# Spacer tensors added among the SBUF operand buffers for the split activations and weights

A Trainium2 kernel in raw Bass, reviewed for correctness before it was run.

## The reference

~~~python
import math
import jax, jax.numpy as jnp
from jax import lax
import numpy as np
D_MODEL = 1024
BATCH = 1
SEQ = 512
DEPTH = 2
CHUNK = 64
HEAD_DIM = 64
ROPE_THETA = 10000.0
EPS = 1e-6
NEG = -1e30
SWA_WINDOW = 128
SWA_CHUNKS = SWA_WINDOW // CHUNK
SWA_Q_HEADS = 8
SWA_KV_HEADS = 2
SWA_GROUP = SWA_Q_HEADS // SWA_KV_HEADS
SWA_WIDTH = SWA_Q_HEADS * HEAD_DIM
SWA_KV_WIDTH = SWA_KV_HEADS * HEAD_DIM
SSM_WIDTH = 256
SSM_GROUP_CH = 16
SSM_GROUPS = SSM_WIDTH // SSM_GROUP_CH
SSM_STATE = 64
SSM_DT_MIN = 1e-3
SSM_DT_MAX = 1e-1
FOX_HEADS = 4
FOX_WIDTH = FOX_HEADS * HEAD_DIM
FOX_BLOCK = 128
MIX_WIDTH = SWA_WIDTH + SSM_WIDTH + FOX_WIDTH
D_FF = 2816
IN_SIZES = (SWA_WIDTH, SWA_KV_WIDTH, SWA_KV_WIDTH, SSM_WIDTH, FOX_WIDTH, FOX_WIDTH, FOX_WIDTH, FOX_HEADS)
IN_WIDTH = sum(IN_SIZES)
IN_SPLITS = tuple(int(s) for s in np.cumsum(IN_SIZES)[:-1])
MIX_SPLITS = (SWA_WIDTH, SWA_WIDTH + SSM_WIDTH)
kernel_name = "hymba_swa_s5_fox_macaron_trunk"
def rms_norm(x, g):
    xf = x.astype(jnp.float32)
    y = xf * lax.rsqrt(jnp.mean(xf * xf, axis=-1, keepdims=True) + EPS)
    return (y * g.astype(jnp.float32)).astype(x.dtype)
def swiglu(x, w_gate, w_up, w_down):
    return (jax.nn.silu(x @ w_gate) * (x @ w_up)) @ w_down
def rope_tables(seq):
    pos = jnp.arange(seq, dtype=jnp.float32)
    inv = ROPE_THETA ** (-jnp.arange(0, HEAD_DIM, 2, dtype=jnp.float32) / HEAD_DIM)
    ang = pos[:, None] * inv[None, :]
    return jnp.cos(ang), jnp.sin(ang)
def apply_rope(x, cos, sin):
    xf = x.astype(jnp.float32)
    x1, x2 = jnp.split(xf, 2, axis=-1)
    c = cos[None, :, None, :]
    s = sin[None, :, None, :]
    return jnp.concatenate([x1 * c - x2 * s, x2 * c + x1 * s], axis=-1).astype(x.dtype)
def shift_chunks(t, o):
    if o == 0:
        return t
    return jnp.concatenate([jnp.zeros_like(t[:, :o]), t[:, :-o]], axis=1)
def swa_sink_attention(q, k, v, sinks, cos, sin):
    bsz, seq = q.shape[0], q.shape[1]
    nc = seq // CHUNK
    q = apply_rope(q.reshape(bsz, seq, SWA_Q_HEADS, HEAD_DIM), cos, sin)
    k = apply_rope(k.reshape(bsz, seq, SWA_KV_HEADS, HEAD_DIM), cos, sin)
    q = q.reshape(bsz, nc, CHUNK, SWA_KV_HEADS, SWA_GROUP, HEAD_DIM)
    kc = k.reshape(bsz, nc, CHUNK, SWA_KV_HEADS, HEAD_DIM)
    vc = v.reshape(bsz, nc, CHUNK, SWA_KV_HEADS, HEAD_DIM)
    offsets = range(SWA_CHUNKS - 1, -1, -1)
    kb = jnp.concatenate([shift_chunks(kc, o) for o in offsets], axis=2)
    vb = jnp.concatenate([shift_chunks(vc, o) for o in offsets], axis=2)
    key_off = jnp.repeat(jnp.arange(SWA_CHUNKS - 1, -1, -1), CHUNK)
    valid = (jnp.arange(nc)[:, None] - key_off[None, :]) >= 0
    s = jnp.einsum('bnqhgd,bnkhd->bnhgqk', q, kb).astype(jnp.float32) * (HEAD_DIM ** -0.5)
    s = jnp.where(valid[None, :, None, None, None, :], s, NEG)
    sink = jnp.broadcast_to(
        sinks.astype(jnp.float32).reshape(1, 1, SWA_KV_HEADS, SWA_GROUP, 1, 1), s.shape[:-1] + (1,))
    p = jax.nn.softmax(jnp.concatenate([s, sink], axis=-1), axis=-1)[..., :-1]
    o = jnp.einsum('bnhgqk,bnkhd->bnqhgd', p.astype(vb.dtype), vb)
    return o.reshape(bsz, seq, SWA_WIDTH)
def _complex_affine_combine(e1, e2):
    a1r, a1i, b1r, b1i = e1
    a2r, a2i, b2r, b2i = e2
    ar = a2r * a1r - a2i * a1i
    ai = a2r * a1i + a2i * a1r
    br = a2r * b1r - a2i * b1i + b2r
    bi = a2r * b1i + a2i * b1r + b2i
    return (ar, ai, br, bi)
def s5_mixer(u, lam_re, lam_im, log_dt, b_re, b_im, c_re, c_im, d_skip, glu_w, glu_b):
    bsz, seq = u.shape[0], u.shape[1]
    f32 = jnp.float32
    uf = u.astype(f32).reshape(bsz, seq, SSM_GROUPS, SSM_GROUP_CH)
    lr = jnp.minimum(lam_re.astype(f32), -1e-4)
    li = lam_im.astype(f32)
    dt = jnp.exp(log_dt.astype(f32))[:, None]
    mag = jnp.exp(lr * dt)
    ab_re = mag * jnp.cos(li * dt)
    ab_im = mag * jnp.sin(li * dt)
    den = lr * lr + li * li
    nr = ab_re - 1.0
    ni = ab_im
    z_re = (nr * lr + ni * li) / den
    z_im = (ni * lr - nr * li) / den
    br, bi = b_re.astype(f32), b_im.astype(f32)
    bb_re = z_re[..., None] * br - z_im[..., None] * bi
    bb_im = z_re[..., None] * bi + z_im[..., None] * br
    bu_re = jnp.einsum('gpc,bsgc->bsgp', bb_re, uf)
    bu_im = jnp.einsum('gpc,bsgc->bsgp', bb_im, uf)
    a_re = jnp.broadcast_to(ab_re, bu_re.shape)
    a_im = jnp.broadcast_to(ab_im, bu_im.shape)
    _, _, h_re, h_im = lax.associative_scan(_complex_affine_combine, (a_re, a_im, bu_re, bu_im), axis=1)
    y = (jnp.einsum('gcp,bsgp->bsgc', c_re.astype(f32), h_re)
         - jnp.einsum('gcp,bsgp->bsgc', c_im.astype(f32), h_im))
    y = y.reshape(bsz, seq, SSM_WIDTH) + d_skip.astype(f32) * uf.reshape(bsz, seq, SSM_WIDTH)
    y = jax.nn.gelu(y)
    y = y * jax.nn.sigmoid(y @ glu_w.astype(f32) + glu_b.astype(f32))
    return y.astype(u.dtype)
def fox_attention(q, k, v, f_logit, f_bias):
    bsz, seq = q.shape[0], q.shape[1]
    nb = seq // FOX_BLOCK
    q = q.reshape(bsz, seq, FOX_HEADS, HEAD_DIM)
    k = k.reshape(bsz, seq, FOX_HEADS, HEAD_DIM)
    v = v.reshape(bsz, seq, FOX_HEADS, HEAD_DIM)
    logf = jax.nn.log_sigmoid(f_logit.astype(jnp.float32) + f_bias.astype(jnp.float32))
    cum = jnp.cumsum(logf, axis=1)
    cum_k = cum.transpose(0, 2, 1)
    qb = q.reshape(bsz, nb, FOX_BLOCK, FOX_HEADS, HEAD_DIM).transpose(1, 0, 2, 3, 4)
    cb = cum.reshape(bsz, nb, FOX_BLOCK, FOX_HEADS).transpose(1, 0, 3, 2)
    key_pos = jnp.arange(seq)
    scale = HEAD_DIM ** -0.5
    def block(args):
        q_blk, c_blk, i = args
        s = jnp.einsum('bqhd,bkhd->bhqk', q_blk, k).astype(jnp.float32) * scale
        s = s + c_blk[..., None] - cum_k[:, :, None, :]
        q_pos = i * FOX_BLOCK + jnp.arange(FOX_BLOCK)
        s = jnp.where(key_pos[None, :] <= q_pos[:, None], s, NEG)
        p = jax.nn.softmax(s, axis=-1).astype(v.dtype)
        return jnp.einsum('bhqk,bkhd->bqhd', p, v)
    out = lax.map(block, (qb, cb, jnp.arange(nb)))
    return out.transpose(1, 0, 2, 3, 4).reshape(bsz, seq, FOX_WIDTH)
def hybrid_mixer(u, w_in, swa_sinks, lam_re, lam_im, log_dt, b_re, b_im, c_re, c_im,
                 d_skip, glu_w, glu_b, fox_f_bias, mix_gain, w_out, cos, sin):
    proj = u @ w_in
    qa, ka, va, us, qc, kc, vc, fc = jnp.split(proj, IN_SPLITS, axis=-1)
    ya = swa_sink_attention(qa, ka, va, swa_sinks, cos, sin)
    yb = s5_mixer(us, lam_re, lam_im, log_dt, b_re, b_im, c_re, c_im, d_skip, glu_w, glu_b)
    yc = fox_attention(qc, kc, vc, fc, fox_f_bias)
    ga, gb, gc = jnp.split(mix_gain, MIX_SPLITS, axis=-1)
    y = jnp.concatenate([rms_norm(ya, ga), rms_norm(yb, gb), rms_norm(yc, gc)], axis=-1)
    return y @ w_out
def setup_inputs(seed: int = 0) -> dict:
    key = jax.random.key(seed)
    ks = jax.random.split(key, 24)
    f32 = jnp.float32
    def nrm(k, shape, scale):
        return jax.random.normal(k, shape, f32) * scale
    x = nrm(ks[0], (BATCH, SEQ, D_MODEL), 1.0)
    norm_gains = 1.0 + nrm(ks[1], (DEPTH, 6, D_MODEL), 0.02)
    ffn1_gate = nrm(ks[2], (DEPTH, D_MODEL, D_FF), D_MODEL ** -0.5)
    ffn1_up = nrm(ks[3], (DEPTH, D_MODEL, D_FF), D_MODEL ** -0.5)
    ffn1_down = nrm(ks[4], (DEPTH, D_FF, D_MODEL), D_FF ** -0.5)
    w_in = nrm(ks[5], (DEPTH, D_MODEL, IN_WIDTH), D_MODEL ** -0.5)
    swa_sinks = nrm(ks[6], (DEPTH, SWA_Q_HEADS), 0.5)
    ssm_lambda_re = -0.5 + nrm(ks[7], (DEPTH, SSM_GROUPS, SSM_STATE), 0.01)
    ssm_lambda_im = (math.pi * jnp.arange(SSM_STATE, dtype=f32)
                     + nrm(ks[8], (DEPTH, SSM_GROUPS, SSM_STATE), 0.01))
    ssm_log_dt = jax.random.uniform(ks[9], (DEPTH, SSM_GROUPS), f32,
                                    math.log(SSM_DT_MIN), math.log(SSM_DT_MAX))
    ssm_b_re = nrm(ks[10], (DEPTH, SSM_GROUPS, SSM_STATE, SSM_GROUP_CH), (2 * SSM_GROUP_CH) ** -0.5)
    ssm_b_im = nrm(ks[11], (DEPTH, SSM_GROUPS, SSM_STATE, SSM_GROUP_CH), (2 * SSM_GROUP_CH) ** -0.5)
    ssm_c_re = nrm(ks[12], (DEPTH, SSM_GROUPS, SSM_GROUP_CH, SSM_STATE), (2 * SSM_STATE) ** -0.5)
    ssm_c_im = nrm(ks[13], (DEPTH, SSM_GROUPS, SSM_GROUP_CH, SSM_STATE), (2 * SSM_STATE) ** -0.5)
    ssm_d = nrm(ks[14], (DEPTH, SSM_WIDTH), 1.0)
    ssm_glu_w = nrm(ks[15], (DEPTH, SSM_WIDTH, SSM_WIDTH), SSM_WIDTH ** -0.5)
    ssm_glu_b = nrm(ks[16], (DEPTH, SSM_WIDTH), 0.01)
    fox_f_bias = jax.random.uniform(ks[17], (DEPTH, FOX_HEADS), f32, 1.0, 5.0)
    mix_norm_gain = 1.0 + nrm(ks[18], (DEPTH, MIX_WIDTH), 0.02)
    w_out = nrm(ks[19], (DEPTH, MIX_WIDTH, D_MODEL), MIX_WIDTH ** -0.5)
    ffn2_gate = nrm(ks[20], (DEPTH, D_MODEL, D_FF), D_MODEL ** -0.5)
    ffn2_up = nrm(ks[21], (DEPTH, D_MODEL, D_FF), D_MODEL ** -0.5)
    ffn2_down = nrm(ks[22], (DEPTH, D_FF, D_MODEL), D_FF ** -0.5)
    return {"x": x, "norm_gains": norm_gains, "ffn1_gate": ffn1_gate, "ffn1_up": ffn1_up,
            "ffn1_down": ffn1_down, "w_in": w_in, "swa_sinks": swa_sinks,
            "ssm_lambda_re": ssm_lambda_re, "ssm_lambda_im": ssm_lambda_im, "ssm_log_dt": ssm_log_dt,
            "ssm_b_re": ssm_b_re, "ssm_b_im": ssm_b_im, "ssm_c_re": ssm_c_re, "ssm_c_im": ssm_c_im,
            "ssm_d": ssm_d, "ssm_glu_w": ssm_glu_w, "ssm_glu_b": ssm_glu_b, "fox_f_bias": fox_f_bias,
            "mix_norm_gain": mix_norm_gain, "w_out": w_out, "ffn2_gate": ffn2_gate,
            "ffn2_up": ffn2_up, "ffn2_down": ffn2_down}
def reference(x, norm_gains, ffn1_gate, ffn1_up, ffn1_down, w_in, swa_sinks,
              ssm_lambda_re, ssm_lambda_im, ssm_log_dt, ssm_b_re, ssm_b_im, ssm_c_re, ssm_c_im,
              ssm_d, ssm_glu_w, ssm_glu_b, fox_f_bias, mix_norm_gain, w_out,
              ffn2_gate, ffn2_up, ffn2_down):
    cos, sin = rope_tables(x.shape[1])
    h = x
    for l in range(DEPTH):
        g = norm_gains[l]
        h = h + 0.5 * rms_norm(swiglu(rms_norm(h, g[0]), ffn1_gate[l], ffn1_up[l], ffn1_down[l]), g[1])
        m = hybrid_mixer(rms_norm(h, g[2]), w_in[l], swa_sinks[l], ssm_lambda_re[l], ssm_lambda_im[l],
                         ssm_log_dt[l], ssm_b_re[l], ssm_b_im[l], ssm_c_re[l], ssm_c_im[l], ssm_d[l],
                         ssm_glu_w[l], ssm_glu_b[l], fox_f_bias[l], mix_norm_gain[l], w_out[l], cos, sin)
        h = h + rms_norm(m, g[3])
        h = h + 0.5 * rms_norm(swiglu(rms_norm(h, g[4]), ffn2_gate[l], ffn2_up[l], ffn2_down[l]), g[5])
    return h
_drawn_inputs = setup_inputs
def setup_inputs(seed=0):
    import zlib
    import numpy as np
    out = dict(_drawn_inputs(seed))
    spreads = {}
    factors = {'swa_sinks': 8.0,
     'ssm_lambda_re': 8.0,
     'ssm_b_re': 2.68,
     'ssm_c_re': 2.684,
     'ssm_c_im': 2.671,
     'ssm_glu_b': 8.0,
     'mix_norm_gain': 2.872}
    for name, (base, spread) in spreads.items():
        noise = np.random.default_rng([zlib.crc32(name.encode()), seed]).standard_normal(out[name].shape)
        drawn = base * np.exp(spread * noise) if base else spread * noise
        out[name] = __import__('jax').numpy.asarray(drawn.astype(out[name].dtype))
    for name, factor in factors.items():
        out[name] = (out[name] * factor).astype(out[name].dtype)
    return out
~~~

## The kernel before

This version passed the check below.

Parts that the change does not touch are left out, as marked.

~~~python
from contextlib import ExitStack
import numpy as np
import concourse.bass as bass
from concourse import mybir
F32 = mybir.dt.float32
F32R = mybir.dt.float32r
BF16 = mybir.dt.bfloat16
I32 = mybir.dt.int32
ALU = mybir.AluOpType
ACT = mybir.ActivationFunctionType
AX = mybir.AxisListType
P = 128
SEQ = 512
D_MODEL = 1024
DEPTH = 2
N_MLOAD = 2
D_FF = 2816
KD = D_MODEL // P
KF = D_FF // P
KH = KF // 2
TOK = SEQ // P
HD = 64
SWA_HEADS, FOX_HEADS = 8, 4
SWA_PAIRS, FOX_PAIRS = SWA_HEADS // 2, FOX_HEADS // 2
QA0, KA0, VA0, US0, QC0, KC0, VC0, FC0, IN_W = 0, 512, 640, 768, 1024, 1280, 1536, 1792, 1796
STATES = 64
ST = 16 * STATES // P
EPS = 1e-6
NEG = -1e30
SCALE = HD ** -0.5
LAG_N, LAG_T, LAG_PV = 2, 3, 4
PROBS = 3
CL = 8
NCH = SEQ // CL
GROUPS = 16
H_FREE = 13
STEPS = 6
STEP_UNIT = {12: 0, 18: 1, 19: 2, 20: 3, 21: 4, 23: 5}
POWER_AT = 12
SET_J = 8
FIRST = (((0,), (0, 1, 2)), ((1,), (0, 1, 2)), ((2,), (0, 1, 2)), ((0, 1, 2), (3,)), ((3,), (0, 1, 2, 3)),
         ((4,), (0, 1, 2, 3)), ((5,), (0, 1, 2, 3)), ((6, 7), (0,)), ((6, 7), (1,)), ((6, 7), (2,)), ((6, 7), (3,)))
FIRST0 = (((0,), (0,)), ((0,), (1,)), ((1,), (0, 1)), ((0, 1), (2,)), ((2,), (0, 1, 2)), ((3,), (0, 1, 2)),
          ((0, 1, 2, 3), (3,)), ((4,), (0, 1, 2, 3)), ((5,), (0, 1, 2, 3)),
          ((6, 7), (0,)), ((6, 7), (1,)), ((6, 7), (2,)), ((6, 7), (3,)))
X_TURN = {3: 4, 4: 5, 5: 6, 8: 7}
P_TURN = 6
GELU_C = float(np.sqrt(2.0 / np.pi))
RAW_SLOTS, SPLIT_SLOTS = 4, 2
N_GU, N_DOWN, N_IN, N_OUT = 2 * KF, 2 * KD, 16, KD
U_GU1 = 0
U_DOWN1 = U_GU1 + N_GU
U_IN = U_DOWN1 + N_DOWN
U_OUT = U_IN + N_IN
U_GU2 = U_OUT + N_OUT
U_DOWN2 = U_GU2 + N_GU
U_LAYER = U_DOWN2 + N_DOWN
STAGE_UNIT = (U_GU1, U_IN, U_GU2)
STAGE_X = (0, 1, 3)
STAGE_GAIN = (0, 2, 4)
X_SIG, X_QA, X_ROT = 2, 3, 4
assert all(u % RAW_SLOTS == 0 for u in (U_DOWN1, U_IN, U_OUT, U_GU2, U_DOWN2, U_LAYER))
COLS = [("us0", US0), ("us1", US0 + P), ("fc", IN_W - P), ("ka", KA0), ("va", VA0),
        ("qa0", QA0), ("qa1", QA0 + P), ("qa2", QA0 + 2 * P), ("qa3", QA0 + 3 * P),
        ("vc0", VC0), ("kc0", KC0), ("qc0", QC0), ("kc1", KC0 + P), ("vc1", VC0 + P), ("qc1", QC0 + P)]
TILE = {name: m for m, (name, _) in enumerate(COLS)}
N_COLS = len(COLS)
N_AHEAD = TILE["vc0"]
IN_BANK0 = (0, 6, 8)
IN_BANK1 = (1, 7) + tuple(range(N_AHEAD, N_COLS))
CUM0 = 96
ITEMS = [("swa", j, None, i, list(range(max(0, i - 1), i + 1))) for j in range(SWA_PAIRS) for i in range(TOK)]
ITEMS += [("fox", j, 2 * j + a, i, list(range(i + 1))) for j in range(FOX_HEADS // 2) for i in range(TOK) for a in range(2)]
N_ITEMS = len(ITEMS)
N_PAIRS = SWA_PAIRS + FOX_PAIRS
def units_of(m):
    return (m, 1) if m < TILE["fc"] else (m, 2) if m == TILE["fc"] else (m + 1, 1)
def bank_of(m):
    if m in IN_BANK0:
        return 0, IN_BANK0.index(m)
    if m in IN_BANK1:
        return 1, IN_BANK1.index(m)
    return {2: 2, 3: 3, 4: 5, 5: 6}[m], None
def gu_slot(u):
    return (0, X_SIG, 1, X_QA)[u] if u < 4 else u % 2
def in_slot(u):
    return (0, X_SIG, X_QA, X_QA, 1)[u] if u < 5 else (u + 1) % 2
def down_slot(i):
    return i % 2
def out_slot(i):
    return (1, 0, X_ROT, X_QA)[i] if i < 4 else i % 2
def out_bank(d):
    return (6, 1, 2, 3, 4, 5, 2, 3)[d]
def gu_pair(f):
    return f if f < 4 else f % 2
def ahead(s, i):
    pi = s % 3
    half = pi == 1 and i in (2, 3)
    slot = in_slot(i) if pi == 1 else gu_slot(i)
    since = ((2, 4, 3, 4, 5, 5, 2) if pi == 1 else (2, 4, 3, 4, 4, 3))[i]
    return (s // 3) * U_LAYER + STAGE_UNIT[pi] + i, slot, KD // 2 * (half and i == 3), KD // 2 if half and i == 2 else KD, since
def third(s):
    return (2, 3) if s % 3 == 1 else (2,)
def fourth(s):
    return 4 if s % 3 == 1 else 3
def by_rows(n):
    return ROWS_FROM <= n < SWA_PAIRS * TOK
def last_item(pr):
    return (pr + 1) * TOK if pr < SWA_PAIRS else SWA_PAIRS * TOK + (pr - SWA_PAIRS + 1) * 2 * TOK
K_ID, K_CAUSAL, K_SWA, K_COS, K_SIN = 0, 128, 256, 512, 1024
K_ALL = 1536
R_GAIN, R_MIX, R_GLUB = 0, 96, 112
R_A = 116
R_LRE, R_LIM, R_LDT = 0, 16, 32
R_B, R_C = 48, 68
def constants():
    t = np.zeros((P, K_ALL), np.float32)
    q = np.arange(P)[:, None]
    k = np.arange(P)[None, :]
    t[:, K_ID:K_ID + P] = np.eye(P, dtype=np.float32)
    t[:, K_CAUSAL:K_CAUSAL + P] = np.where(k <= q, 0.0, NEG)
    t[:, K_SWA:K_SWA + P] = np.where((q < 64) & (k >= 64), 0.0, NEG)
    t[:, K_SWA + P:K_SWA + 2 * P] = np.where((q < 64) & (k >= 64), NEG, 0.0)
    inv = (np.float32(10000.0) ** (-np.arange(0, HD, 2, dtype=np.float32) / np.float32(HD))).astype(np.float32)
    ang = np.arange(SEQ, dtype=np.float32)[:, None] * inv[None, :]
    row = np.arange(P)
    t[:, K_COS:K_COS + SEQ] = np.cos(ang).T[row % 32]
    sign = np.where(row % 64 < 32, -1.0, 1.0).astype(np.float32)[:, None]
    t[:, K_SIN:K_SIN + SEQ] = np.sin(ang).T[row % 32] * sign
    return t
def build(nc, x, norm_gains, ffn1_gate, ffn1_up, ffn1_down, w_in, swa_sinks, lam_re, lam_im, log_dt,
          b_re, b_im, c_re, c_im, d_skip, glu_w, glu_b, fox_f_bias, mix_gain, w_out,
          ffn2_gate, ffn2_up, ffn2_down, const, out):
    ssm_v = nc.dram_tensor("ssm_v", (DEPTH, P, 4, SEQ), F32, kind="Internal").ap()
    ssm_c = nc.dram_tensor("ssm_c", (DEPTH, P, 4 * SEQ), F32, kind="Internal").ap()
    ssm_t = nc.dram_tensor("ssm_t", (DEPTH, P, GROUPS, P), F32, kind="Internal").ap()
    mix_u = nc.dram_tensor("mix_u", (DEPTH, 2, P, SEQ), F32, kind="Internal").ap()
    mix_y = nc.dram_tensor("mix_y", (DEPTH, 2, P, SEQ), F32, kind="Internal").ap()
    with ExitStack() as ctx:
        def sb(name, shape, dt=F32):
            return ctx.enter_context(nc.sbuf_tensor(name, shape, dt))
        def sem(name):
            return ctx.enter_context(nc.semaphore(name))
        hT = sb("hT", [P, KD, SEQ])
        with ExitStack() as alias:
            hrow = alias.enter_context(nc.sbuf_tensor("hrow", [P, KD, SEQ], F32))
        xl = sb("xl", [P, KD, SEQ], F32R)
        with ExitStack() as alias:
            yF = alias.enter_context(nc.sbuf_tensor("yF", [P, KD, SEQ], F32))
        xh = sb("xh", [P, KD, SEQ], F32R)
        raw = sb("raw", [P, RAW_SLOTS, KH, P])
        wh = sb("wh", [P, SPLIT_SLOTS, KH, P], F32R)
        wl = sb("wl", [P, SPLIT_SLOTS, KH, P], F32R)
        with ExitStack() as alias:
            whx = alias.enter_context(nc.sbuf_tensor("whx", [P, KD, P], F32R))
            wlx = alias.enter_context(nc.sbuf_tensor("wlx", [P, KD, P], F32R))
        sig = sb("sig", [P, 2, SEQ])
        full = sb("full", [P, 2, SEQ])
        sq = sb("sq", [P, 2, SEQ])
        acc = sb("acc", [P, SEQ])
        rstd = sb("rstd", [P, SEQ])
        prm = sb("prm", [P, R_A])
        ident = sb("ident", [P, P])
        identb = sb("identb", [P, P], BF16)
        maskb = sb("maskb", [P, K_COS - K_CAUSAL], BF16)
        ones = sb("ones", [P, P])
        eps_t = sb("eps_t", [P, 1])
        ln_t = sb("ln_t", [P, 1])
        sinks = sb("sinks", [P, DEPTH, SWA_HEADS])
        nsinks = sb("nsinks", [P, DEPTH, SWA_HEADS])
        fbias = sb("fbias", [P, DEPTH])
        ssm = sb("ssm", [P, 18, DEPTH * ST])
        dskT = sb("dskT", [P, GROUPS])
        rotc = sb("rotc", [P, 2, ST, NCH])
        dec = sb("dec", [P, ST, NCH])
        wk = sb("wk", [P, 5, ST])
        stat = sb("stat", [P, PROBS, 8])
        rrow = sb("rrow", [P, TOK])
        sb("pad", [P, PAD])
        mk = sb("mk", [P, 3 * P], BF16)
        with ExitStack() as inside:
            Hh = inside.enter_context(nc.sbuf_tensor("Hh", [P, KF, SEQ], F32R))
            Hl = inside.enter_context(nc.sbuf_tensor("Hl", [P, KF, SEQ], F32R))
        with ExitStack() as alias:
            alias.enter_context(nc.sbuf_tensor("par_head", [P, 8, SEQ], F32))
            par = alias.enter_context(nc.sbuf_tensor("par", [P, 2, SEQ], F32))
            maskf = alias.enter_context(nc.sbuf_tensor("maskf", [P, K_COS - K_CAUSAL], F32))
            alias.enter_context(nc.sbuf_tensor("par_rest", [P, 12 * SEQ - (K_COS - K_CAUSAL)], F32))
            xrow = alias.enter_context(nc.sbuf_tensor("xrow", [P, KD, SEQ], F32))
        with ExitStack() as setup:
            def at(name, shape):
                return setup.enter_context(nc.sbuf_tensor(name, shape, F32))
            at("hh_head", [P, H_FREE, SEQ])
            bbd = at("bbd", [P, 2, ST, CL, 16])
            prod = at("prod", [P, 2, ST, CL, 16])
            cT = at("cT", [P, 2, ST, 16])
            pw_b = at("pw_b", [P, 2, ST, CL])
            pw_c = at("pw_c", [P, 2, ST, CL])
            at("hl_head", [P, H_FREE, SEQ])
            with ExitStack() as over:
                bnat = over.enter_context(nc.sbuf_tensor("bnat", [P, 2, ST, 16], F32))
                bbar = over.enter_context(nc.sbuf_tensor("bbar", [P, 2, ST, 16], F32))
            cad = at("cad", [P, 2, ST, CL, 16])
            cnat = at("cnat", [P, 2, 2, P])
            evict = at("evict", [P, 2, SEQ])
            resp = at("resp", [P, GROUPS, 16])
            ptmp = at("ptmp", [P, 2, 32 * ST])
            dtmp = at("dtmp", [P, GROUPS, 16])
        with ExitStack() as alias:
            whq = alias.enter_context(nc.sbuf_tensor("whq", [P, KD, P], F32R))
            wlq = alias.enter_context(nc.sbuf_tensor("wlq", [P, KD, P], F32R))
        qa = sb("qa", [P, SWA_PAIRS, SEQ])
        with ExitStack() as alias:
            vmat = alias.enter_context(nc.sbuf_tensor("vmat", [P, 2, ST, P], F32))
        qf = sb("qf", [P, FOX_HEADS, SEQ])
        us = sb("us", [P, 2, SEQ])
        with ExitStack() as alias:
            yM = alias.enter_context(nc.sbuf_tensor("yM", [P, KD, SEQ], F32))
        kz = sb("kz", [P, 4, SEQ])
        with ExitStack() as alias:
            cmat = alias.enter_context(nc.sbuf_tensor("cmat", [P, 2, ST, P], F32))
        kf = sb("kf", [P, FOX_HEADS, SEQ])
        va = sb("va", [P, TOK, P])
        vc = sb("vc", [P, FOX_PAIRS, TOK, P])
        vT = sb("vT", [P, SEQ])
        cosr = sb("cosr", [P, 2, SEQ])
        with ExitStack() as alias:
            tmat = alias.enter_context(nc.sbuf_tensor("tmat", [P, GROUPS, P], F32))
        yB = sb("yB", [P, 2, SEQ])
        sb("tmat_rest", [P, 2, SEQ])
        with ExitStack() as alias:
            whr = alias.enter_context(nc.sbuf_tensor("whr", [P, KD, P], F32R))
            wlr = alias.enter_context(nc.sbuf_tensor("wlr", [P, KD, P], F32R))
        rot = sb("rot", [P, 4, SEQ])
        gst = sb("gst", [P, 2, SEQ])
        hst = sb("hst", [P, 2, SEQ])
        u8 = sb("u8", [P, GROUPS, NCH])
        prob = sb("prob", [P, PROBS, SEQ])
        probT = sb("probT", [P, 2, SEQ])
        gluw = sb("gluw", [P, 2, 2 * P])
        branch_r = [hst[:, 0, :], hst[:, 1, :], gst[:, 0, :]]
        ps = [ctx.enter_context(nc.psum_tensor(f"ps{b}", [P, SEQ], F32)) for b in range(8)]
        S_BANK, PT_BANK, PV_BANK, Y_BANK = (2, 3), 4, 0, (5, 7)
        def score_bank(n, a):
            return ps[(S_BANK, Y_BANK)[a][n % 2]][:, 0:2 * P] if by_rows(n) else ps[S_BANK[n % 2]][:, a * 2 * P:(a + 1) * 2 * P]
        VT_BANK = (4, 6, 6)
        SET_BANK = (4, 5)
        BU_BANK, POST_BANK, PRE_BANK = (6, 7), 6, 7
        DOWN = (4, 5)
        GLU_BANK = (5, 7)
        ROW_BANK = ((0, 1), (2, 3), (7, 4), (5, 6))
        BRANCH = ((6, 0, 3, 4 * P), (5, 4, 5, 2 * P), (7, 6, 7, 2 * P))
        landed = [sem(f"weight_landed{i}") for i in range(RAW_SLOTS)]
        w_hi = sem("weight_hi_ready")
        w_split = sem("weight_split_ready")
        unit_done = sem("unit_multiplied")
        gu_free = sem("gate_up_banks_free")
        si_v = sem("silu_step_by_vector")
        si_a = sem("silu_step_by_scalar")
        h_full = sem("ffn_inside_ready")
        h_hi = sem("ffn_inside_hi_ready")
        h_lo = sem("ffn_inside_split_ready")
        sq_rdy = sem("square_of_output_ready")
        yv = sem("gained_output_ready")
        yn = sem("normed_output_ready")
        y_used = sem("output_bank_used")
        post_sum = sem("post_norm_sum_ready")
        post_r = sem("post_norm_rstd_ready")
        h_new = sem("residual_tile_ready")
        psq = sem("square_for_pre_norm_ready")
        sq_sum = sem("squares_added_up")
        b_sq = sem("branch_square_ready")
        b_add = sem("branch_squares_added")
        b_mm = sem("branch_square_summed")
        pre_mm = sem("pre_norm_sum_ready")
        pre_r = sem("pre_norm_rstd_ready")
        ln_rdy = sem("norm_logarithm_ready")
        x_full = sem("branch_tile_ready")
        x_hi = sem("input_tile_hi_ready")
        x_rdy = sem("input_tile_split_ready")
        dve_c = sem("vector_step")
        act_c = sem("scalar_step")
        pool_c = sem("pool_step")
        sp_gate = sem("sync_gate")
        pool_gate = sem("pool_gate")
        s_in = sem("params_landed")
        s_in2 = [sem(f"input_half{i}_landed") for i in range(2)]
        s_par = sem("late_params_landed")
        s_small = sem("sinks_and_bias_landed")
        s_set = sem("params_spread")
        prm_rdy = sem("params_in_columns")
        s_set2 = sem("params_transposed")
        s_xt = sem("input_transposed")
        s_ssm = sem("ssm_scalars_ready")
        s_act0 = sem("ssm_function_done")
        m_load = sem("mixer_params_landed")
        z_bc = sem("ssm_b_and_c_landed")
        z_bb = sem("ssm_input_matrix_ready")
        z_vd = sem("ssm_matrix_step_by_vector")
        z_mm = sem("ssm_matrix_step_by_tensor")
        g_mm = sem("ssm_direct_matrix_half_ready")
        o_mm = sem("ssm_output_half_multiplied")
        z_ev = sem("ssm_matrix_step_copied")
        z_st = [sem(f"ssm_input_matrix_stored{i}") for i in range(2)]
        z_cst = sem("ssm_output_matrix_stored")
        z_zero = sem("ssm_direct_matrix_cleared")
        z_tst = sem("ssm_direct_matrix_stored")
        z_done = sem("ssm_set_up_done")
        mat_ld = sem("ssm_input_matrix_landed")
        mat_ld2 = sem("ssm_output_matrices_landed")
        u_st = sem("ssm_input_stored")
        u_ld = sem("ssm_input_by_chunk_landed")
        y_st = sem("ssm_gelu_stored")
        y_ld = sem("ssm_gelu_by_channel_landed")
        kz_zero = sem("padded_keys_cleared")
        proj_free = [sem(f"projection_bank{i}_free") for i in range(2)]
        us_rdy = sem("ssm_input_ready")
        swp = sem("swapped_halves_ready")
        qk_rdy = sem("rotated_tile_ready")
        fox_rdy = sem("fox_q_or_k_ready")
        vt_rdy = sem("value_columns_ready")
        vt_mm = sem("values_transposed")
        v_rdy = sem("values_ready")
        f_x = sem("forget_logits_ready")
        f_e = sem("forget_exp_ready")
        f_ln = sem("forget_log_ready")
        cum_rdy = sem("forget_sum_ready")
        aug_ld = sem("forget_rows_landed")
        bu_free = sem("ssm_input_banks_free")
        bu_mm = sem("ssm_input_multiplied")
        rot_rdy = sem("ssm_products_ready")
        sc_rdy = sem("ssm_scanned")
        hs_rdy = sem("ssm_states_ready")
        sy_mm = sem("ssm_output_multiplied")
        s_mm = sem("scores_ready")
        mk_rdy = sem("row_masks_ready")
        s_max = sem("score_max_ready")
        s_exp = sem("score_exp_ready")
        s_prob = sem("probs_ready")
        pt_mm = sem("probs_transposed")
        pt_rdy = sem("probs_T_ready")
        pv_mm = sem("items_attended")
        o_free = sem("pair_output_ready")
        y0_rdy = sem("ssm_output_ready")
        gl_v = sem("glu_step_by_vector")
        gl_a = sem("glu_step_by_scalar")
        gl_lg = sem("glu_logits_ready")
        gl_mm = sem("glu_multiplied")
        br_ln = sem("branch_logarithm_ready")
        br_r = sem("branch_rstd_ready")
        s_hrow = sem("residual_rows_transposed")
        s_hcopy = sem("residual_rows_copied")
        s_row = sem("output_rows_transposed")
# ... lines 354 to 848 left out
        def _(act):
# ... lines 850 to 1006 left out
            def mixer(l):
# ... lines 1008 to 1110 left out
                for s in range(N_ITEMS + LAG_PV):
# ... lines 1112 to 1132 left out
                    if s - 1 in GELU_AT:
                        T = GELU_AT.index(s - 1)
# ... lines 1135 to 1187 left out
        def _(dve):
            V = nc.vector
# ... lines 1190 to 1223 left out
            def ssm_angles():
# ... lines 1225 to 1235 left out
                PI = float(np.nextafter(np.float32(np.pi), np.float32(0)))
# ... lines 1237 to 1411 left out
            def mixer(l):
# ... lines 1413 to 1474 left out
                def ssm_turn():
                    dve.wait_ge(bu_mm, l + 1)
                    C, S = (rotc[:, ri, :, :].rearrange("p t c -> p (t c)") for ri in range(2))
# ... lines 1478 to 1573 left out
                for s_ in range(N_ITEMS + LAG_N):
# ... lines 1575 to 1587 left out
                    if s_ in GELU_AT:
                        T = GELU_AT.index(s_)
# ... lines 1590 to 1595 left out
                    if s_ - 2 in GELU_AT:
                        T = GELU_AT.index(s_ - 2)
# ... lines 1598 to 1673 left out
        def _(pool):
            G = nc.gpsimd
# ... lines 1676 to 1800 left out
            for l in range(DEPTH):
# ... lines 1802 to 1827 left out
                C, S = (rotc[:, ri, :, :].rearrange("p t c -> p (t c)") for ri in range(2))
# ... lines 1829 to 1851 left out
EXP_LN_SET = 6
SPIN_START = 12
SPLIT_BEHIND = {0: (4, 5), 4: (6,), 5: (7,)}
OUT_SPLIT_AT = {21: 0, 22: 1, 30: 2, 31: 3}
OUT_AT = {27: (0,), 28: (1,), 29: (2,), 30: (3,), 31: (4,), 32: (5,)}
SPIN_HOLE, SPIN_AT = 18, {3: 12}
PAD = 24
ROWS_FROM = 6
SQUARE_AT = {12: 0, 13: 1, 16: 2, 20: 3, 22: 4, 23: 5, 28: 6}
SUM_AT = {22: 0, 25: 1}
ADD_AT = {14: 1, 17: 2, 21: 3, 24: 5}
GELU_AT = (7, 11)
GLU_AT = 17
GATE_STEPS = {1: ((0, 0),), 2: ((0, 1), (1, 0)), 3: ((0, 2), (1, 1)), 4: ((1, 2),)}
LOW_AT = {3: 11, 8: 12, 12: 13, 15: 14}
PROJECT_AT = {0: 9, 4: 10, 8: 11, 12: 12, 16: 13, 19: 14}
VALUES_AT = (None, 8, 20)
SSM_IN_AHEAD, TURN_AHEAD, SSM_OUT_AT = 7, 10, 4
XHI_AT = {24: 0, 25: 1, 26: 2, 27: 3, 28: 4, 29: 5}
XLO_AT = {25: 0, 26: 1, 27: 2, 28: 3, 29: 4, 30: 5}
_INS = ["x", "norm_gains", "ffn1_gate", "ffn1_up", "ffn1_down", "w_in", "swa_sinks", "ssm_lambda_re",
        "ssm_lambda_im", "ssm_log_dt", "ssm_b_re", "ssm_b_im", "ssm_c_re", "ssm_c_im", "ssm_d", "ssm_glu_w",
        "ssm_glu_b", "fox_f_bias", "mix_norm_gain", "w_out", "ffn2_gate", "ffn2_up", "ffn2_down"]
def kernel(**inputs):
# ... lines 1876 to 1879 left out
    for name in _INS:
        a = np.ascontiguousarray(inputs[name])
        arrays[f"in_{name}"] = a
        args.append(nc.dram_tensor(f"in_{name}", a.shape, mybir.dt.from_np(a.dtype), kind="ExternalInput").ap())
    arrays["const"] = constants()
    args.append(nc.dram_tensor("const", (P, K_ALL), F32, kind="ExternalInput").ap())
    args.append(nc.dram_tensor("out", (1, SEQ, D_MODEL), F32, kind="ExternalOutput").ap())
# ... lines 1887 to 1890 left out
~~~

## The change

The change shifts the start addresses of `xh`, `wh` and `wl` within an SBUF partition by inserting three small unused tensors, `pad_xh`, `pad_wh` and `pad_wl`. The hi and lo operands of the split matmuls then start at staggered offsets. The spacers total 256 bytes per partition, so every later buffer moves by the same whole amount. No instruction, semaphore or schedule is altered.

~~~diff
--- before.py
+++ after.py
@@ -146,11 +146,14 @@
             hrow = alias.enter_context(nc.sbuf_tensor("hrow", [P, KD, SEQ], F32))
         xl = sb("xl", [P, KD, SEQ], F32R)
         with ExitStack() as alias:
             yF = alias.enter_context(nc.sbuf_tensor("yF", [P, KD, SEQ], F32))
+        sb("pad_xh", [P, 16])
         xh = sb("xh", [P, KD, SEQ], F32R)
         raw = sb("raw", [P, RAW_SLOTS, KH, P])
+        sb("pad_wh", [P, 16])
         wh = sb("wh", [P, SPLIT_SLOTS, KH, P], F32R)
+        sb("pad_wl", [P, 32])
         wl = sb("wl", [P, SPLIT_SLOTS, KH, P], F32R)
         with ExitStack() as alias:
             whx = alias.enter_context(nc.sbuf_tensor("whx", [P, KD, P], F32R))
             wlx = alias.enter_context(nc.sbuf_tensor("wlx", [P, KD, P], F32R))
~~~

## The check

The check is the build for the chip, then a run in the instruction-level simulator with its race detector on. The run must end, and the outputs must be finite and agree with the reference within bounds. The ways it can end:

A. it passes
B. a data race: two accesses to the same memory (SBUF, PSUM or DRAM) that nothing orders, a PSUM bank conflict among them
C. a semaphore race: a wait that different increments can meet, or an increment or clear that is not ordered with a wait and can change what the wait sees
D. deadlock or hang: instructions wait on each other for ever, whether the build finds the cycle, the simulator stops, or the run times out
E. NaN or inf turns up in an output or on the way
F. wrong values: finite, but they differ from the reference by more than the check allows
G. a read of memory that was never written or still holds another tile's data, or an access out of bounds
H. the build refuses the kernel: no space, an operand or instruction that the hardware rules do not allow, or a check of the builder such as low-precision accumulation
I. the chip stops the program with an error

## The review, before the run

The diff only moves addresses. The risks are therefore space, aliases that relied on exact placement, alignment and reads of unwritten bytes.

**Space.** Per-partition bytes in the old layout:
- `hT`, `xl` and `xh` take 3 × 16384 = 49152.
- `raw` takes 22528, and `wh` and `wl` take 11264 each, which reaches 94208.
- `sig`, `full`, `sq`, `acc` and `rstd` reach 110592.
- The small tensors from `prm` to `mk` bring the total to about 121856 if each is rounded to 32 bytes.
- `Hh` plus `Hl` take 90112. The mixer group from `qa` to `gluw` also sums to exactly 90112.

The peak was about 211968. The Trainium skill's SBUF page gives about 208 KiB usable, or 212992, which leaves roughly 1 KiB. The pads add 64 + 64 + 128 = 256, giving 212224. This fits unless the allocator rounds far more coarsely or reserves most of that margin.

**Aliases opened before a pad.** `hrow` is allocated and released before `xl`, so it still coincides with `xl`. `yF` is different. It is released before `sb("pad_xh", [P, 16])`, so it now starts 64 bytes below `xh`. Hence `yF[:, d, 0:16]` overlays `xh[:, d-1, 496:512]`, with the pad standing in for d = 0. The rest of `yF[:, d]` overlays `xh[:, d, 0:496]`. Any order kept only tile by tile would now be broken. This is the place that deserves the least trust.

- *Old `xh` reads against `yF` writes.* The names, sizes and stage layout make `yF` the FFN down output. A down tile contracts over all KF = 22 inside tiles. Each inside tile needs gate and up products over all eight `xh` tiles. The gate/up units precede the down units on the tensor queue (`U_DOWN1 = U_GU1 + N_GU`), and matmuls complete in order. The evacuation that fills a `yF` tile must follow a down product, so every `xh` tile is dead by then, whichever index is overlaid.
- *`yF` reads against new `xh` writes.* The next `xh` likely needs the pre-norm rstd. That is a sum over D_MODEL and needs all eight new residual tiles, each of which consumes its `yF` tile (`h_new`, `psq`, `sq_sum`, `pre_mm`, `pre_r`). The dependence covers all tiles, so a neighbour's 16 columns are covered too, as far as the names show.
- *Mixer.* The out projection reads `xh` while output tiles are evacuated, and that output has its own buffer `yM` over `kz` and `kf`. The last in-projection column starts at item 19 (`PROJECT_AT`), and `XHI_AT` starts at item 24. These are accesses through `xh` itself, whose own indexing is unchanged.
- *Last stage.* The row output uses `hrow` (over `xl`), and no later `xh` is produced.

The evacuation and residual code is among the omitted lines, so the exact waits are inferred from the dataflow and the semaphore names.

**Aliases after the pads.** `whx` and `wlx` are opened after `wl`, so they still cover exactly `sig` and `full`. The `Hh`/`Hl` family (`par`, `xrow`, setup scratch, `whq`, `vmat`, `yM`, `cmat`, `tmat`, `whr`) is allocated from one common base. That base moves as a block, so its internal offsets are unchanged. The setup halves still sum to 45056 each.

**Alignment.** All pads are multiples of 64 bytes. F32 and F32R operands need 4-byte starts, and the BF16 tensors stay aligned. Every tensor still starts at partition 0, so quadrant rules are untouched.

**Uninitialised reads.** Nothing names the pads. `pad_xh` is reached only through `yF[:, 0, 0:16]`, which the evacuation writes with the rest of its tile. The last 16 columns of `xh[:, 7]` fall outside `yF` and belong to `xh` alone.

**Semaphores, PSUM and numerics.** No increment, wait, bank or arithmetic changes. A new deadlock, semaphore race or bank conflict has no source in this diff.

Chances: A 90%, B 4%, C 0.5%, D 0.5%, E 0.5%, F 1%, G 0.5%, H 2.5%, I 0.5%.

Forecast: A

## The result

The version read memory that it had not written, or went out of bounds.

~~~text
RuntimeError: Attempt to read data for sbuf tensor yF (id: 9) accessed memory that's potentially conflicting with
  - xh (line 141, 
~~~

## The repair

A later version passed the same check. Against the failing version:

~~~diff
--- before.py
+++ after.py
@@ -139,21 +139,21 @@
     with ExitStack() as ctx:
         def sb(name, shape, dt=F32):
             return ctx.enter_context(nc.sbuf_tensor(name, shape, dt))
         def sem(name):
             return ctx.enter_context(nc.semaphore(name))
         hT = sb("hT", [P, KD, SEQ])
         with ExitStack() as alias:
             hrow = alias.enter_context(nc.sbuf_tensor("hrow", [P, KD, SEQ], F32))
         xl = sb("xl", [P, KD, SEQ], F32R)
+        sb("pad_xh", [P, 16])
         with ExitStack() as alias:
             yF = alias.enter_context(nc.sbuf_tensor("yF", [P, KD, SEQ], F32))
-        sb("pad_xh", [P, 16])
         xh = sb("xh", [P, KD, SEQ], F32R)
         raw = sb("raw", [P, RAW_SLOTS, KH, P])
         sb("pad_wh", [P, 16])
         wh = sb("wh", [P, SPLIT_SLOTS, KH, P], F32R)
         sb("pad_wl", [P, 32])
         wl = sb("wl", [P, SPLIT_SLOTS, KH, P], F32R)
         with ExitStack() as alias:
             whx = alias.enter_context(nc.sbuf_tensor("whx", [P, KD, P], F32R))
             wlx = alias.enter_context(nc.sbuf_tensor("wlx", [P, KD, P], F32R))
~~~

## Why

**The fault.** The cause is the position of one added line. In the failing version `yF` is allocated and released inside `with ExitStack() as alias:`, then comes `sb("pad_xh", [P, 16])`, then `xh = sb("xh", [P, KD, SEQ], F32R)`. The alias is made by placement: `yF` takes the first free bytes after `xl`, gives them back, and the next allocation starts there.

Before the change that next allocation was `xh`, of the same shape and element size, so the two buffers coincided exactly. After the change the next allocation is the pad, and `xh` starts 16 × 4 = 64 bytes later.

**The arithmetic.** Let `yF` start at byte B of each partition. A tile is 512 × 4 = 2048 bytes.
- `yF[:, d]` covers B + 2048d to B + 2048d + 2047.
- `xh[:, d]` covers B + 64 + 2048d to B + 64 + 2048d + 2047.
- So `yF[:, d, 16:512]` lies on `xh[:, d, 0:496]`. For d ≥ 1, `yF[:, d, 0:16]` lies on `xh[:, d-1, 496:512]`.
- `yF[:, 0, 0:16]` lies on the pad, and the last 16 columns of `xh[:, 7]` lie outside `yF`.

Each `yF` tile from the second on thus shares bytes with two `xh` tiles, where it used to share with one. The simulator stopped at a read of `yF` and named `xh` as a tensor in conflict. Line 141 in the message is the `return` inside the helper `sb`, which every `sb(...)` tensor shares; the name `xh` is what identifies the buffer.

**Order of events.** One account fits the message:
- The next `xh` is written tile by tile while later `yF` tiles are still to be read. A write of `xh[:, d]` then replaces the first 16 columns of `yF[:, d+1]` before they are read. With exact overlay the same order would be harmless.
- The order that held tile by tile is not safe under the partial overlap.

The instructions that write and read `yF` and `xh` are among the lines left out, and the message is cut off after `xh (line 141, `.

**The repair.** It moves `sb("pad_xh", [P, 16])` above the `with ExitStack() as alias:` that opens `yF`. `yF` and `xh` then both start right after the pad and coincide again, tile for tile. `xh` and everything after it keep the addresses they had in the failing version; only `yF` moves, by 64 bytes. As nothing else differs, the offset between `yF` and `xh` is the cause.

This is a cure and not a silencing. It restores the exact overlay of `yF` and `xh` under which the earlier version passed, and no check is switched off.

`pad_wh` and `pad_wl` have nothing to do with the fault: both stand unchanged in the passing version. So do the aliases after them, such as `whx` and `wlx`, which open after `pad_wl` and still lie on `sig` and `full`. `hrow` is released directly before `xl`, with no pad between, and was never disturbed.

## On a chip

This is not settled. The Trainium skill's SBUF page describes accesses that run past a tensor's row as simply reaching whatever is allocated next in the partition, so a chip would not be expected to object to the overlap itself. If a new `xh` tile really lands before the next `yF` tile is read, 16 of that tile's 512 columns would be silently wrong.

## The review in hindsight

The review found the place. It worked out that `yF` "now starts 64 bytes below `xh`", gave the right overlay tile by tile, and called it "the place that deserves the least trust".

It went wrong when it closed the suspicion: "The dependence covers all tiles, so a neighbour's 16 columns are covered too." It rested on every write of the next `xh` waiting for the pre-norm rstd, and in this kernel the write of `xh[:, d]` waits only for `h_new` of its own tile. The review itself said the waits were "inferred from the dataflow and the semaphore names", so no line closed the point, yet it still gave A 90%.

It also asked whether accesses were ordered and whether the bytes were written, but not how the simulator's check of whose bytes are being read would treat two tensors that overlap in part. G got 0.5%.

The visible lines were enough for more doubt. The pad stands between the alias block and its host, while `hrow` directly before `xl` shows the pattern intact. A deliberate alias that has stopped coinciding is a changed contract.

Its findings on space, on alignment and on the aliases after the pads agree with the repaired version, which keeps all three pads and passes.

## What to carry to other kernels

When a spacer or any new allocation goes into a list where buffers share memory by order of allocation, check for each alias which tensor now starts at its base. A pad meant for a host buffer belongs before the alias block, not between the block and the host. Here a 64-byte shift between two buffers of equal shape made every tile but one at an end of each buffer overlap two tiles of the other, so an argument that held tile by tile must be made again from lines of code. Remember that the simulator can refuse a read because of whose bytes they are.
